# RG-LRU background pipeline: stage order, buffer depth and pacing against the gate projections

A Trainium2 kernel in Tile, reviewed for correctness before it was run.

## The reference

~~~python
import math
import jax, jax.numpy as jnp
from jax import lax
import numpy as np
D_MODEL = 1024
BATCH = 1
SEQ = 512
DEPTH = 1
N_META = 16
EPS = 1e-6
D_HY = 512
HY_GROUPS = 8
HY_SHORT = 3
HY_EMB = 33
HY_BANDS = (HY_EMB - 1) // 2
HY_FFN = 64
HY_TARGET = 1e-2
HY_DECAY_HI = 0.3
HY_DECAY_LO = 1.5
D_RG = 1024
RG_HEADS = 8
RG_HEAD_DIM = D_RG // RG_HEADS
RG_CONV = 4
RG_C = 8.0
PEER_HEADS = 8
N_KEYS = 128
N_EXPERTS = N_KEYS * N_KEYS
D_KEY = 256
D_HALF = D_KEY // 2
PEER_TOPK = 16
PEER_CHUNK = 16
D_IN = 3 * D_HY + 2 * D_RG + 2 * D_MODEL
kernel_name = 'hybrid_hyena_rglru_peer_encoder'
def rmsnorm(x, g):
    xf = x.astype(jnp.float32)
    y = xf * lax.rsqrt(jnp.mean(xf * xf, axis=-1, keepdims=True) + EPS)
    return (y * g.astype(jnp.float32)).astype(x.dtype)
def hyena_filter(L, w1, b1, w2, b2, w3, b3, freq):
    f32 = jnp.float32
    t = jnp.linspace(0.0, 1.0, L, dtype=f32)[:, None]
    w = (2.0 * math.pi / L) * jnp.arange(L, dtype=f32)[:, None]
    bands = jnp.linspace(1e-4, HY_BANDS - 1, HY_BANDS, dtype=f32)[None, :]
    z = jnp.concatenate([t, jnp.cos(bands * w), -jnp.sin(bands * w)], axis=-1)
    freq = freq.astype(f32)
    hdn = jnp.sin(freq[0] * (z @ w1.astype(f32) + b1.astype(f32)))
    hdn = jnp.sin(freq[1] * (hdn @ w2.astype(f32) + b2.astype(f32)))
    k = (hdn @ w3.astype(f32) + b3.astype(f32)).reshape(L, 2, D_HY)
    deltas = jnp.abs(jnp.linspace(math.log(HY_TARGET) / HY_DECAY_HI,
                                  math.log(HY_TARGET) / HY_DECAY_LO, D_HY, dtype=f32))
    k = k * jnp.exp(-t * deltas)[:, None, :]
    k_fwd, k_bwd = k[:, 0], k[:, 1]
    return jnp.concatenate([k_fwd, jnp.zeros((1, D_HY), f32), k_bwd[:0:-1]], axis=0)
def fft_long_conv(u, k_full, skip):
    L = u.shape[1]
    uf = u.astype(jnp.float32)
    U = jnp.fft.rfft(uf, n=2 * L, axis=1)
    K = jnp.fft.rfft(k_full, axis=0)
    y = jnp.fft.irfft(U * K[None], n=2 * L, axis=1)[:, :L]
    return (y + uf * skip.astype(jnp.float32)).astype(u.dtype)
def hyena_branch(hy_in, conv_w, conv_b, w1, b1, w2, b2, w3, b3, freq, skip, w_proj):
    B, L, _ = hy_in.shape
    hp = jnp.pad(hy_in, ((0, 0), (1, 1), (0, 0)))
    u = hp[:, 0:L] * conv_w[0] + hp[:, 1:L + 1] * conv_w[1] + hp[:, 2:L + 2] * conv_w[2] + conv_b
    x0, x1, v = u[..., :D_HY], u[..., D_HY:2 * D_HY], u[..., 2 * D_HY:]
    k_full = hyena_filter(L, w1, b1, w2, b2, w3, b3, freq)
    y = fft_long_conv(v * x1, k_full, skip) * x0
    return y @ w_proj
def rglru_direction(x, conv_w, conv_b, gate_w, gate_b, lam):
    B, L, _ = x.shape
    xp = jnp.pad(x, ((0, 0), (RG_CONV - 1, 0), (0, 0)))
    xc = conv_b + sum(xp[:, RG_CONV - 1 - j:RG_CONV - 1 - j + L] * conv_w[j] for j in range(RG_CONV))
    xh = xc.reshape(B, L, RG_HEADS, RG_HEAD_DIM)
    gates = jnp.einsum('blhi,ghij->gblhj', xh, gate_w).reshape(2, B, L, D_RG)
    gates = gates.astype(jnp.float32) + gate_b.astype(jnp.float32)[:, None, None, :]
    r = jax.nn.sigmoid(gates[0])
    i = jax.nn.sigmoid(gates[1])
    log_a = -RG_C * r * jax.nn.softplus(-lam.astype(jnp.float32))
    a = jnp.exp(log_a)
    mult = jnp.sqrt(-jnp.expm1(2.0 * log_a))
    mult = mult.at[:, 0].set(1.0)
    b = mult * i * xc.astype(jnp.float32)
    def combine(p, q):
        a1, b1 = p
        a2, b2 = q
        return a1 * a2, a2 * b1 + b2
    _, h = lax.associative_scan(combine, (a, b), axis=1)
    return h.astype(x.dtype)
def rglru_branch(rg_x, rg_g, conv_w, conv_b, gate_w, gate_b, lam, w_proj):
    h_f = rglru_direction(rg_x, conv_w[0], conv_b[0], gate_w[0], gate_b[0], lam[0])
    h_b = rglru_direction(rg_x[:, ::-1], conv_w[1], conv_b[1], gate_w[1], gate_b[1], lam[1])[:, ::-1]
    y = (h_f + h_b) * jax.nn.gelu(rg_g)
    return y @ w_proj
def peer(x, wq, keys, u_tab, v_tab):
    B, L, D = x.shape
    K = PEER_TOPK
    q = (x @ wq).reshape(B, L, PEER_HEADS, 2, D_HALF)
    s = jnp.einsum('blhpd,hpkd->blhpk', q, keys).astype(jnp.float32)
    ts, ti = lax.top_k(s, K)
    cand = ts[..., 0, :, None] + ts[..., 1, None, :]
    cs, ci = lax.top_k(cand.reshape(B, L, PEER_HEADS, K * K), K)
    e1 = jnp.take_along_axis(ti[..., 0, :], ci // K, axis=-1)
    e2 = jnp.take_along_axis(ti[..., 1, :], ci % K, axis=-1)
    experts = e1 * N_KEYS + e2
    g = jax.nn.softmax(cs, axis=-1).astype(x.dtype)
    nc = L // PEER_CHUNK
    hk = PEER_HEADS * K
    def to_chunks(a, last):
        return a.reshape(B, nc, PEER_CHUNK, last).transpose(1, 0, 2, 3).reshape(nc, B * PEER_CHUNK, last)
    xs = (to_chunks(x, D), to_chunks(experts.reshape(B, L, hk), hk), to_chunks(g.reshape(B, L, hk), hk))
    def chunk_fn(args):
        xt, et, gt = args
        act = jax.nn.gelu(jnp.einsum('td,tkd->tk', xt, u_tab[et])) * gt
        return jnp.einsum('tk,tkd->td', act, v_tab[et])
    out = lax.map(chunk_fn, xs)
    return out.reshape(nc, B, PEER_CHUNK, D).transpose(1, 0, 2, 3).reshape(B, L, D)
def setup_inputs(seed: int = 0) -> dict:
    key = jax.random.key(seed)
    ks = iter(jax.random.split(key, 40))
    f32 = jnp.float32
    def nrm(shape, scale):
        return jax.random.normal(next(ks), shape, f32) * scale
    L_TOT = SEQ + N_META
    x = nrm((BATCH, SEQ, D_MODEL), 1.0)
    meta = nrm((N_META, D_MODEL), 1.0)
    g_final = 1.0 + nrm((D_MODEL,), 0.02)
    g_mix = 1.0 + nrm((DEPTH, D_MODEL), 0.02)
    w_in = nrm((DEPTH, D_MODEL, D_IN), D_MODEL ** -0.5)
    b_gate = nrm((DEPTH, 2 * D_MODEL), 0.02)
    hy_conv_w = nrm((DEPTH, HY_SHORT, 3 * D_HY), HY_SHORT ** -0.5)
    hy_conv_b = nrm((DEPTH, 3 * D_HY), 0.02)
    hy_w1 = nrm((DEPTH, HY_EMB, HY_FFN), HY_EMB ** -0.5)
    hy_b1 = nrm((DEPTH, HY_FFN), 0.1)
    hy_w2 = nrm((DEPTH, HY_FFN, HY_FFN), HY_FFN ** -0.5)
    hy_b2 = nrm((DEPTH, HY_FFN), 0.1)
    hy_w3 = nrm((DEPTH, HY_FFN, 2 * D_HY), (HY_FFN * L_TOT / 4.0) ** -0.5)
    hy_b3 = nrm((DEPTH, 2 * D_HY), L_TOT ** -0.5)
    hy_freq = 1.0 + nrm((DEPTH, 2, HY_FFN), 0.02)
    hy_skip = nrm((DEPTH, D_HY), 1.0)
    hy_out = nrm((DEPTH, D_HY, D_MODEL), D_HY ** -0.5)
    rg_conv_w = nrm((DEPTH, 2, RG_CONV, D_RG), RG_CONV ** -0.5)
    rg_conv_b = nrm((DEPTH, 2, D_RG), 0.02)
    rg_gate_w = nrm((DEPTH, 2, 2, RG_HEADS, RG_HEAD_DIM, RG_HEAD_DIM), RG_HEAD_DIM ** -0.5)
    rg_gate_b = nrm((DEPTH, 2, 2, D_RG), 0.02)
    a_c = jax.random.uniform(next(ks), (DEPTH, 2, D_RG), f32, minval=0.9, maxval=0.999)
    a_base = a_c ** (1.0 / RG_C)
    rg_lambda = jnp.log(a_base) - jnp.log1p(-a_base)
    rg_out = nrm((DEPTH, D_RG, D_MODEL), D_RG ** -0.5)
    w_out = nrm((DEPTH, D_MODEL, D_MODEL), D_MODEL ** -0.5)
    g_ffn = 1.0 + nrm((DEPTH, D_MODEL), 0.02)
    peer_wq = nrm((DEPTH, D_MODEL, PEER_HEADS * D_KEY), D_MODEL ** -0.5)
    peer_keys = nrm((DEPTH, PEER_HEADS, 2, N_KEYS, D_HALF), D_HALF ** -0.5)
    peer_u = nrm((DEPTH, N_EXPERTS, D_MODEL), D_MODEL ** -0.5)
    peer_v = nrm((DEPTH, N_EXPERTS, D_MODEL), PEER_HEADS ** -0.5)
    return {'x': x, 'meta': meta, 'g_final': g_final, 'g_mix': g_mix, 'w_in': w_in, 'b_gate': b_gate,
            'hy_conv_w': hy_conv_w, 'hy_conv_b': hy_conv_b, 'hy_w1': hy_w1, 'hy_b1': hy_b1,
            'hy_w2': hy_w2, 'hy_b2': hy_b2, 'hy_w3': hy_w3, 'hy_b3': hy_b3, 'hy_freq': hy_freq,
            'hy_skip': hy_skip, 'hy_out': hy_out, 'rg_conv_w': rg_conv_w, 'rg_conv_b': rg_conv_b,
            'rg_gate_w': rg_gate_w, 'rg_gate_b': rg_gate_b, 'rg_lambda': rg_lambda, 'rg_out': rg_out,
            'w_out': w_out, 'g_ffn': g_ffn, 'peer_wq': peer_wq, 'peer_keys': peer_keys,
            'peer_u': peer_u, 'peer_v': peer_v}
def reference(x, meta, g_final, g_mix, w_in, b_gate, hy_conv_w, hy_conv_b, hy_w1, hy_b1, hy_w2, hy_b2,
              hy_w3, hy_b3, hy_freq, hy_skip, hy_out, rg_conv_w, rg_conv_b, rg_gate_w, rg_gate_b,
              rg_lambda, rg_out, w_out, g_ffn, peer_wq, peer_keys, peer_u, peer_v):
    B = x.shape[0]
    h = jnp.concatenate([jnp.broadcast_to(meta.astype(x.dtype)[None], (B, N_META, D_MODEL)), x], axis=1)
    s_hy = 3 * D_HY
    s_rx = s_hy + D_RG
    s_rg = s_rx + D_RG
    for l in range(DEPTH):
        n = rmsnorm(h, g_mix[l])
        proj = n @ w_in[l]
        y_hy = hyena_branch(proj[..., :s_hy], hy_conv_w[l], hy_conv_b[l], hy_w1[l], hy_b1[l], hy_w2[l],
                            hy_b2[l], hy_w3[l], hy_b3[l], hy_freq[l], hy_skip[l], hy_out[l])
        y_rg = rglru_branch(proj[..., s_hy:s_rx], proj[..., s_rx:s_rg], rg_conv_w[l], rg_conv_b[l],
                            rg_gate_w[l], rg_gate_b[l], rg_lambda[l], rg_out[l])
        gl = proj[..., s_rg:] + b_gate[l]
        merged = jax.nn.sigmoid(gl[..., :D_MODEL]) * y_hy + jax.nn.sigmoid(gl[..., D_MODEL:]) * y_rg
        h = h + merged @ w_out[l]
        h = h + peer(rmsnorm(h, g_ffn[l]), peer_wq[l], peer_keys[l], peer_u[l], peer_v[l])
    h = rmsnorm(h, g_final)
    return h[:, N_META:]
_drawn_inputs = setup_inputs
def setup_inputs(seed=0):
    import zlib
    import numpy as np
    out = dict(_drawn_inputs(seed))
    spreads = {}
    factors = {'g_final': 2.783, 'b_gate': 4.938, 'hy_freq': 5.827, 'rg_gate_b': 7.492}
    for name, (base, spread) in spreads.items():
        noise = np.random.default_rng([zlib.crc32(name.encode()), seed]).standard_normal(out[name].shape)
        drawn = base * np.exp(spread * noise) if base else spread * noise
        out[name] = __import__('jax').numpy.asarray(drawn.astype(out[name].dtype))
    for name, factor in factors.items():
        out[name] = (out[name] * factor).astype(out[name].dtype)
    return out
~~~

## The kernel before

This version deadlocked:

~~~text
DeadlockException: Deadlock detected!
Tile gb_3526 (needed by I-3527, InstActivation from kernel.py::428) is waiting for a slot of tag 'gg' of pool 'rx' (bufs=8); all of that tag's slots are held by gb_3134, gb_3203, gb_3270, gb_3353, gb_3430, gb_3462, gg_1763, gg_1805.
Tile wf_3579 (needed by I-3580, InstDMACopy from kernel.py::88) is waiting for a slot of tag 'wf' (without tag= or offset=, a tile's tag is its name) of pool 'wp' (bufs=3); all of that tag's slots are held by wf_3403, wf_3435, wf_3499.
Tile ps_hy_3581 (needed by I-3582, InstMatmult from kernel.py::78) is waiting for a slot of tag 'pp' of pool 'psf' (bufs=2); all of that tag's slots are held by ps_p_3437, ps_p_3501.
If the tiles on a line above must be live at the same time, raise bufs= for their tag or give some of them another tag.
  line 1248, in kernel: with tile.TileContext(nc) as tc:
~~~

Parts that the change does not touch are left out, as marked.

~~~python
import math
from contextlib import ExitStack
import numpy as np
import concourse.bass as bass
import concourse.tile as tile
from concourse import mybir
F32 = mybir.dt.float32
F16 = mybir.dt.float16
U32 = mybir.dt.uint32
AF = mybir.ActivationFunctionType
OP = mybir.AluOpType
AX = mybir.AxisListType
PSUM = bass.MemoryType.PSUM
DRAM = bass.MemoryType.DRAM
D = 1024
SEQ = 512
META = 16
L = SEQ + META
HL = L // 2
EPS = 1e-6
D_HY = 512
FFN = 64
NK = 128
TOPK = 16
MAGIC = 12582912.0
FN = 5
FC = 106
NF = FN * FC
EC = 88
NCAND = 50
TG = 64
TD = SEQ - TG
CH = 16
NCH = TD // CH
S_N = 64.0
S_W = 2048.0
S_K = 1024.0
S_C = 64.0
S_E = 16.0
S_Y = 4.0
S_YH = 16.0
S_HO = 1024.0
S_XC = 32.0
S_RGW = 512.0
S_YR = 16.0
S_M = 32.0
S_KEY = 512.0
S_G = 4096.0
S_P = 64.0
S_V = 128.0
VEC = {}
_o = 0
for _n, _c in (('g_mix', 8), ('g_ffn', 8), ('g_final', 8), ('b_gate', 16), ('hy_conv_w', 36), ('hy_conv_b', 12),
               ('hy_skip', 4), ('rg_conv_w', 64), ('rg_conv_b', 16), ('rg_gate_b', 32), ('rg_lambda', 16)):
    VEC[_n] = (_o, _c)
    _o += _c
NVEC = _o
class Kernel:
    def __init__(self, ctx, tc, a, out, dbg=None):
        self.ctx, self.tc, self.nc, self.a, self.out = ctx, tc, tc.nc, a, out
        self.dbg = dbg
        self.keep = ctx.enter_context(tc.tile_pool(name="keep", bufs=1))
        self.wp = ctx.enter_context(tc.tile_pool(name="wp", bufs=1))
        self.jobs = []
        self.loaded = {}
        self.ready = {}
        self.nl = 0
        self.evac = None
        self.nr = 0
    def dump(self, name, ap):
        if self.dbg is not None and name in self.dbg:
            self.nc.sync.dma_start(self.dbg[name], ap)
    def split(self, hi, lo, src, s):
        self.nc.scalar.activation(hi, src, AF.Copy, scale=s)
        self.nc.vector.scalar_tensor_tensor(lo, src, s, hi, op0=OP.mult, op1=OP.subtract)
    def mm3(self, ps, lh, ll, rh, rl, first, last):
        mm = self.nc.tensor.matmul
        mm(ps, lh, rh, start=first, stop=False)
        mm(ps, lh, rl, start=False, stop=False)
        mm(ps, ll, rh, start=False, stop=last)
    WF = 3
    RGP = 0.8
    WH = 4
    def w_load(self, upto):
        while self.nl <= min(upto, len(self.jobs) - 1):
            src, s, n, dst = self.jobs[self.nl]
            t = self.wp.tile([128, D], F32, name="wf", bufs=self.WF)
            self.nc.sync.dma_start(t[:, :n], src)
            self.loaded[self.nl] = t
            self.nl += 1
    def w_prep(self, upto):
        while self.nr <= min(upto, len(self.jobs) - 1):
            i = self.nr
            self.w_load(i)
            src, s, n, dst = self.jobs[i]
            t = self.loaded.pop(i)
            if dst is None:
                h = self.wp.tile([128, 2, D], F16, name="wh", bufs=self.WH)
                hi, lo = h[:, 0, :n], h[:, 1, :n]
                self.ready[i] = h
            else:
                hi, lo = dst()
                self.ready[i] = None
            self.split(hi, lo, t[:, :n], s)
            self.nr += 1
            self.w_load(i + self.WF)
    def w_get(self, i):
        self.w_prep(i + self.WH - 2)
        return self.ready.pop(i)
    def sumsq(self, pool, ps, x, n, c):
        nc = self.nc
        halves = 2 if n > 512 else 1
        w = n // halves
        sq = pool.tile([128, n], F32, name="sq", bufs=2)
# ... lines 115 to 117 left out
    def rsqrt_mean(self, pool, ps, n, y):
        nc = self.nc
        halves = 2 if n > 512 else 1
        ms = pool.tile([128, n], F32, name="ms")
        t = pool.tile([128, n], F32, name="rt")
# ... lines 123 to 128 left out
    def norm_apply(self, pool, tag, x, g, rs, dst, n):
        nc = self.nc
        prev = None
        for c in range(9):
            if c < 8:
                nt = pool.tile([128, n], F32, name="nt_" + g, tag=tag, bufs=2)
# ... lines 135 to 143 left out
    def sin_args(self, pool, ps, bias, freq):
        nc = self.nc
        arg = pool.tile([FFN, L], F32, name="arg", tag="arg", bufs=2)
        kk = pool.tile([FFN, L], F32, name="kk", tag="arg", bufs=2)
# ... lines 148 to 158 left out
    def filter_mlp(self, p, psum, layer, hs, h1, h2):
# ... lines 160 to 163 left out
        ps = psum.tile([128, 2, 512], F32, name="ps_f", tag="pg")
# ... lines 165 to 170 left out
    def filter_taps(self, p, psum, w3, h2, pq, dec):
        nc, a = self.nc, self.a
        wf = p.tile([FFN + 1, D_HY], F32, name="w3f")
# ... lines 174 to 176 left out
        def mms(j):
            n = min(FC, L - j * FC)
            ps = psum.tile([128, 2, 512], F32, name="ps_k", tag="pg")
# ... lines 180 to 183 left out
        def taps(j, ps):
            n = min(FC, L - j * FC)
            for s in range(2):
                kp = p.tile([FC, D_HY], F32, name="kp", bufs=4)
# ... lines 188 to 191 left out
                if j == 0:
                    nc.vector.tensor_tensor(kp[0:1], kp[0:1], kp0[0:1], OP.add)
                    nc.vector.tensor_scalar(kp[0:1], kp[0:1], 0.5, None, op0=OP.mult)
                    nc.vector.tensor_copy(kp0[0:1], kp[0:1])
                    self.split(pq[:n, 0, 0, j, :], pq[:n, 0, 1, j, :], kp0[:n], S_K)
                self.split(pq[:n, s, 0, j, :], pq[:n, s, 1, j, :], kp[:n], S_K)
        prev = None
        for j in range(FN):
# ... lines 200 to 206 left out
    def filter_dft(self, p, psum, hy, pq, kri):
        nc, a = self.nc, self.a
        kcs = []
        def load(f):
            if f < FN:
                kc = p.tile([FC, 2, 2, FN, FC], F16, name="kc", bufs=3)
                nc.sync.dma_start(kc, a["kdft"][f])
                kcs.append(kc)
        for f in range(2):
            load(f)
        yield
        for f in range(FN):
            load(f + 2)
            kc = kcs[f]
            ps = psum.tile([128, 2, 512], F32, name="ps_kf", tag="pg")
# ... lines 222 to 226 left out
            kr = hy.tile([FC, 2, D_HY], F32, name="kri", tag="kr", bufs=FN + 1)
            nc.scalar.activation(kr, ps[:FC], AF.Copy, scale=1.0 / (S_K * S_C))
            kri.append(kr)
            yield
    def flush_evac(self):
# ... lines 232 to 234 left out
    def proj(self, psum, full, evac, bg=()):
# ... lines 236 to 238 left out
        ps = psum.tile([128, 2, 512], F32, name="ps_p", tag="pp")
        n = self.n
        for c in range(8):
            lh, ll = w[:, 0, c * 128:(c + 1) * 128], w[:, 1, c * 128:(c + 1) * 128]
            if full:
                for x, y in ((lh, 0), (lh, 1), (ll, 0)):
                    for h in range(2):
                        nc.tensor.matmul(ps[:, h, :HL], x, n[:, y, c, h * HL:(h + 1) * HL],
                                         start=(c == 0 and x is lh and y == 0), stop=(c == 7 and x is ll))
            else:
                self.mm3(ps[:, 0, :], lh, ll, n[:, 0, c, META:], n[:, 1, c, META:], c == 0, c == 7)
        self.flush_evac()
# ... lines 251 to 253 left out
    def front(self, xt, acc):
        nc, tc, a, keep = self.nc, self.tc, self.a, self.keep
        ctx = ExitStack()
        psum = ctx.enter_context(tc.tile_pool(name="psf", bufs=2, space=PSUM))
        fr = ctx.enter_context(tc.tile_pool(name="fr", bufs=1))
        jobs = self.jobs
        w_in = a["w_in"]
        def add(src, s, n=D, dst=None):
            jobs.append((src, s, n, dst))
        p3 = {}
        for i in range(4):
# ... lines 265 to 274 left out
        for kind, i in seq[:3]:
            add(w_in[(12 if kind == "r" else 28) + i], S_W)
        for i in range(4):
            def d(i=i):
                v = p3["rgw"].rearrange("p s u j -> p s (u j)")
                return v[:, 0, i * D:(i + 1) * D], v[:, 1, i * D:(i + 1) * D]
            add(a["rg_gate_w"][:, i * D:(i + 1) * D], S_RGW, D, d)
        rgw_job = len(jobs) - 1
        for kind, i in seq[3:]:
            add(w_in[(12 if kind == "r" else 28) + i], S_W)
        for i in range(8):
            add(a["hy_out"][i], S_HO, 512)
            add(a["rg_out"][i], S_W)
        for i in range(8):
            add(a["w_out"][i], S_W)
        self.w0 = len(jobs)
        for i in range(4):
            jobs.append((a["wq"][i], S_W, D, None))
        for i in range(2):
            jobs.append((a["keys"][:, i * D:(i + 1) * D], S_KEY, D,
                         lambda i=i: (self.ksv[:, 0, i * D:(i + 1) * D], self.ksv[:, 1, i * D:(i + 1) * D])))
        for i in range(4, 16):
            jobs.append((a["wq"][i], S_W, D, None))
        self.u0 = len(jobs)
        for i in range(128):
            jobs.append((a["peer_u"][i], S_W, D, None))
        self.v0 = len(jobs)
        for i in range(128):
            jobs.append((a["peer_v"][i], S_V, D, None))
        self.vt = keep.tile([128, NVEC], F32, name="vt")
        self.ones = keep.tile([128, 128], F32, name="ones")
        nc.gpsimd.memset(self.ones, 1.0)
        n = fr.tile([128, 2, 8, L], F16, name="n", tag="n")
        self.n = n
        y_hy = fr.tile([128, 2, 4, SEQ], F16, name="y_hy")
        p2 = ctx.enter_context(ExitStack())
        hy = p2.enter_context(tc.tile_pool(name="hy", bufs=1))
        kri = []
        pf = ctx.enter_context(ExitStack())
        fp = pf.enter_context(tc.tile_pool(name="filt", bufs=1, side="right"))
        hs = fp.tile([FFN + 1, L + 2 * FFN + 4], F32, name="hs")
# ... lines 316 to 320 left out
        self.ident = keep.tile([128, 128], F32, name="ident")
        nc.sync.dma_start(self.ident, a["ident"])
        for name, shape, dt in (("iota", [128, 128], F16), ("iof", [128, NCAND], F32), ("sel", [128, 2, 128], F32),
                                ("fold", [128, TG], F32)):
            t = keep.tile(shape, dt, name=name)
            nc.gpsimd.dma_start(t, a[name])
            setattr(self, name, t)
        h1 = fp.tile([FFN, L], F32, name="h1")
        h2 = fp.tile([FFN + 1, L], F32, name="h2")
        pq = fp.tile([FC, 2, 2, FN, D_HY], F16, name="pq")
        dec = fp.tile([FC, FN, D_HY], F32, name="dec")
        w3 = fp.tile([FFN + 1, 2 * D_HY], F32, name="w3")
# ... lines 333 to 338 left out
        with tc.tile_pool(name="nrm", bufs=1, side="right") as np_:
            pn = psum.tile([128, 2, 512], F32, name="ps_n", tag="pp")
# ... lines 341 to 343 left out
            rs = np_.tile([128, L], F32, name="rs")
# ... lines 345 to 353 left out
        u = hy.tile([128, 4, L], F32, name="u")
        def conv3(ps, blk, dst, lo):
            pad = hy.tile([128, L + 2], F32, name="pad", bufs=2)
# ... lines 357 to 368 left out
        for i in range(4):
            pair = {}
            def ev_v(ps, i=i, pair=pair):
                pair["v"] = hy.tile([128, L], F32, name="vv", bufs=2)
                conv3(ps, 8 + i, pair["v"], 0)
            def ev_x(ps, i=i, pair=pair):
                xx = hy.tile([128, L], F32, name="xx", bufs=2)
                conv3(ps, 4 + i, xx, 0)
                nc.vector.tensor_tensor(u[:, i, :], pair["v"], xx, OP.mult)
            self.proj(psum, True, ev_v, (bg,) if i else ())
            self.proj(psum, True, ev_x, (bg,) if i else ())
            if i == 1:
                next(dft)
# ... lines 382 to 388 left out
        rx = ctx.enter_context(tc.tile_pool(name="rx", bufs=1, side="right"))
        xctx = ctx.enter_context(ExitStack())
        x0 = xctx.enter_context(tc.tile_pool(name="x0p", bufs=1, side="right")).tile([128, 4, SEQ], F32, name="x0")
# ... lines 392 to 396 left out
        def ev_gelu(ps):
            t = rx.tile([128, SEQ], F32, name="gg", bufs=8)
            nc.scalar.activation(t, ps[:, 0, :], AF.Gelu_apprx_tanh, scale=1.0 / (S_N * S_W))
            gelus.append(t)
        for i in range(8):
            self.proj(psum, False, ev_gelu, (bg, sp))
# ... lines 403 to 410 left out
        l3 = ctx.enter_context(tc.tile_pool(name="l3", bufs=1))
        rgw = l3.tile([128, 2, 32, 128], F16, name="rgw")
        p3["rgw"] = rgw
        y_rg = l3.tile([128, 2, 8, SEQ], F16, name="y_rg")
        with tc.tile_pool(name="ru", bufs=1, side="right") as ru:
            rgx = {}
            gts = [[], []]
            def ev_r(ps, h):
                t = ru.tile([128, L + 6], F32, name="rgx", bufs=4)
# ... lines 420 to 424 left out
            def ev_g(ps, o):
                t = l3.tile([128, SEQ], F32, name="ga", bufs=8) if o < 8 else \
                    rx.tile([128, SEQ], F32, name="gb", tag="gg", bufs=8)
                nc.scalar.activation(t, ps[:, 0, :], AF.Tanh, scale=0.5 / (S_N * S_W), bias=self.hbg[:, o:o + 1])
                gts[o // 8].append(t)
            bg = self.rglru(ru, psum, rgx, gelus, rgw, y_rg)
            for i, (kind, o) in enumerate(seq):
                if i == 2:
                    self.w_prep(rgw_job)
                if i == 3:
                    self.wi += 4
                b = (bg,) if i and int(i * self.RGP) > int((i - 1) * self.RGP) else ()
                if kind == "r":
                    self.proj(psum, True, lambda ps, o=o: ev_r(ps, o), b)
                else:
                    self.proj(psum, False, lambda ps, o=o: ev_g(ps, o), b)
            self.flush_evac()
# ... lines 442 to 444 left out
        mp = ctx.enter_context(tc.tile_pool(name="mp", bufs=1, side="right"))
        mg = fr.tile([128, 2, 8, SEQ], F16, name="mg", tag="n")
        for i in range(8):
            wh = self.w_get(self.wi)
            self.wi += 1
            ph = psum.tile([128, 2, 512], F32, name="ps_hy", tag="pp")
# ... lines 451 to 458 left out
            ma = mp.tile([128, SEQ], F32, name="ma", bufs=2)
            mb = mp.tile([128, SEQ], F32, name="mb", bufs=2)
            nc.vector.scalar_tensor_tensor(ma, gts[0][i], 1.0, ph[:, 0, :], op0=OP.add, op1=OP.mult)
            nc.vector.scalar_tensor_tensor(mb, gts[1][i], 1.0, ph[:, 1, :], op0=OP.add, op1=OP.mult)
            nc.vector.scalar_tensor_tensor(ma, ma, (S_W * S_YR) / (S_HO * S_YH), mb, op0=OP.mult, op1=OP.add)
            self.split(mg[:, 0, i, :], mg[:, 1, i, :], ma, 0.5 * S_M / (S_W * S_YR))
        self.dump("mg", mg)
        pn = psum.tile([128, 2, 512], F32, name="ps_n2", tag="pg")
        for i in range(8):
            w = self.w_get(self.wi)
            self.wi += 1
            ps = psum.tile([128, 2, 512], F32, name="ps_o", tag="pp")
# ... lines 471 to 478 left out
        self.rs2 = keep.tile([128, SEQ], F32, name="rs2")
# ... lines 480 to 482 left out
    def small_params(self):
        nc, keep = self.nc, self.keep
        self.hbg = keep.tile([128, 16], F32, name="hbg")
        nc.vector.tensor_scalar(self.hbg, self.vec('b_gate', 0, 16), 0.5, None, op0=OP.mult)
        self.hrb = keep.tile([128, 32], F32, name="hrb")
# ... lines 488 to 490 left out
        def t16(name):
            return keep.tile([128, 16], F32, name=name)
        ab, th, num, den, z, z2, s = (t16("sp%d" % i) for i in range(7))
        nc.vector.tensor_scalar(ab, lam, -1.0, None, op0=OP.mult)
        nc.vector.tensor_tensor(ab, ab, lam, OP.max)
        yield
        nc.scalar.activation(th, ab, AF.Tanh, scale=1.0 / 16)
        nc.vector.tensor_scalar(num, th, -1.0, 1.0, op0=OP.mult, op1=OP.add)
        nc.vector.tensor_scalar(den, th, 1.0, None, op0=OP.add)
        nc.vector.reciprocal(den, den)
        yield
# ... lines 502 to 523 left out
    def hyena_conv(self, psum, hy, u, x0, kri, y_hy):
        nc, tc, a = self.nc, self.tc, self.a
        with tc.tile_pool(name="hc", bufs=1, side="right") as p:
            ud = p.tile([EC, 2, 2, 3, NF], F16, name="ud")
            nc.sync.dma_start(ud, a["udft"])
            iv = p.tile([FC, 2, 2, FN, HL], F16, name="iv")
            nc.sync.dma_start(iv, a["idft"])
            eo = p.tile([EC, 2, 2, 3, D_HY], F16, name="eo")
            fold = []
            for i in range(4):
                f = p.tile([128, 2, HL], F32, name="fold", bufs=4)
                nc.vector.tensor_tensor(f[:, 0, :], u[:, i, HL:], u[:, i, HL - 1::-1], OP.add)
                nc.vector.tensor_tensor(f[:, 1, :], u[:, i, HL:], u[:, i, HL - 1::-1], OP.subtract)
                fold.append(f)
            yield
            def tr(s, j):
                pt = psum.tile([128, 2, 512], F32, name="ps_t", tag="pg")
                for i in range(4):
                    nc.tensor.transpose(pt[:EC, 0, i * 128:(i + 1) * 128], fold[i][:, s, j * EC:(j + 1) * EC],
                                        self.ident)
                return lambda: self.split(eo[:, s, 0, j, :], eo[:, s, 1, j, :], pt[:EC, 0, :], S_E)
            ri = []
            def fwd(f):
                ps = psum.tile([128, 2, 512], F32, name="ps_u", tag="pg")
# ... lines 548 to 552 left out
                def post():
                    t = p.tile([FC, 4, D_HY], F32, name="yt", bufs=1)
# ... lines 555 to 562 left out
                    rf = hy.tile([FC, 2, 2, D_HY], F16, name="ri", tag="kr", bufs=FN + 1)
                    for s in range(2):
                        self.split(rf[:, s, 0, :], rf[:, s, 1, :], t[:, 2 * s, :], S_Y / (S_E * S_C))
                    ri.append(rf)
                return post
            sc = 1.0 / (S_Y * S_C * 2 * L)
            def inv(i):
                cs = slice(i * 128, (i + 1) * 128)
                ps = psum.tile([128, 2, 512], F32, name="ps_y", tag="pg")
# ... lines 572 to 575 left out
                def post():
                    ye = p.tile([128, HL], F32, name="ye", bufs=1)
                    yv = p.tile([128, SEQ], F32, name="yv", bufs=1)
# ... lines 579 to 585 left out
                    nc.vector.tensor_tensor(yv, yv, x0[:, i, :], OP.mult)
                    self.split(y_hy[:, 0, i, :], y_hy[:, 1, i, :], yv, S_YH)
                return post
            post = None
            for k in range(6):
                nxt = tr(*divmod(k, 3))
                if post is not None:
                    post()
                post = nxt
                if k % 2 == 1:
                    yield
            post()
            post = None
            for f in range(FN):
                nxt = fwd(f)
                if post is not None:
                    post()
                post = nxt
                yield
            post()
            yield
            post = None
            for i in range(4):
                nxt = inv(i)
                if post is not None:
                    post()
                post = nxt
                yield
            post()
            yield
    def rglru(self, p, psum, rgx, gelus, rgw, y_rg):
        nc = self.nc
        units = [(h, d) for h in range(8) for d in range(2)]
        def conv(h, d):
            xc = p.tile([128, L], F32, name="xc", bufs=3)
            x = rgx[h]
            w0 = 32 * d
            def sh(j):
                o = 3 - j if d == 0 else 3 + j
                return x[:, o:o + L]
            nc.scalar.activation(xc, sh(0), AF.Identity, scale=self.vec('rg_conv_w', w0 + h),
                                 bias=self.vec('rg_conv_b', d * 8 + h))
            for j in (1, 2, 3):
                nc.vector.scalar_tensor_tensor(xc, sh(j), self.vec('rg_conv_w', w0 + j * 8 + h), xc,
                                               op0=OP.mult, op1=OP.add)
            return xc
        def gates(h, d, xs):
            out = []
            for g in range(2):
                ps = psum.tile([128, 2, 512], F32, name="ps_g", tag="pg")
                un = d * 16 + g * 8 + h
                lh, ll = rgw[:, 0, un, :], rgw[:, 1, un, :]
                for wi, (w, y) in enumerate(((lh, 0), (lh, 1), (ll, 0))):
                    for hf in range(2):
                        nc.tensor.matmul(ps[:, hf, :HL], w, xs[:, y, hf * HL:(hf + 1) * HL],
                                         start=wi == 0, stop=wi == 2)
                out.append(ps)
            return out
        def acts(h, d, ps):
            th = []
            for g in range(2):
                un = d * 16 + g * 8 + h
                t = p.tile([128, L], F32, name="th", bufs=3)
                nc.scalar.activation(t.rearrange("p (h w) -> p h w", h=2), ps[g][:, :, :HL], AF.Tanh,
                                     scale=0.5 / (S_XC * S_RGW), bias=self.hrb[:, un:un + 1])
                th.append(t)
            return th
        def unit(h, d, xc, th):
            dh = d * 8 + h
            av = p.tile([128, L], F32, name="av", bufs=5)
            tv = p.tile([128, L], F32, name="tv", bufs=5)
            ix = p.tile([128, L], F32, name="ix", bufs=5)
            nc.scalar.activation(av, th[0], AF.Exp, scale=self.spn[:, dh:dh + 1], bias=self.spn[:, dh:dh + 1])
            nc.scalar.activation(tv, th[0], AF.Tanh, scale=self.sp4[:, dh:dh + 1], bias=self.sp4[:, dh:dh + 1])
            nc.vector.scalar_tensor_tensor(ix, th[1], 1.0, xc, op0=OP.add, op1=OP.mult)
            a2 = p.tile([128, L], F32, name="a2", tag="th", bufs=3)
            nc.scalar.activation(a2, av, AF.Square)
            nc.vector.scalar_tensor_tensor(tv, a2, 1.0, tv, op0=OP.add, op1=OP.mult)
            return av, tv, ix
        def batch(h0, us):
            for n, (av, tv, ix) in enumerate(us):
                nc.scalar.activation(tv, tv, AF.Sqrt, scale=0.25)
                e = 0 if n % 2 == 0 else L - 1
                nc.gpsimd.memset(tv[:, e:e + 1], 0.5)
            out = []
            for k in range(2):
                hs = []
                for d in range(2):
                    av, tv, ix = us[2 * k + d]
                    nc.vector.tensor_tensor(ix, ix, tv, OP.mult)
                    hh = p.tile([128, L], F32, name="hh", bufs=3)
                    r = slice(None) if d == 0 else slice(L - 1, None, -1)
                    nc.vector.tensor_tensor_scan(hh[:, r], av[:, r], ix[:, r], 0.0, OP.mult, OP.add)
                    hs.append(hh)
                s = hs[0][:, META:]
                nc.vector.tensor_tensor(s, s, hs[1][:, META:], OP.add)
                nc.vector.tensor_tensor(s, s, gelus[h0 + k], OP.mult)
                yield
                self.split(y_rg[:, 0, h0 + k, :], y_rg[:, 1, h0 + k, :], s, S_YR)
        xc = {0: conv(*units[0])}
        yield
        gp = {}
        us = []
        bat = None
        for k in range(len(units) + 1):
            th = acts(*units[k - 1], gp.pop(k - 1)) if k else None
            if k < len(units):
                xs = p.tile([128, 2, L], F16, name="xs", bufs=2)
                self.split(xs[:, 0, :], xs[:, 1, :], xc[k], S_XC)
                gp[k] = gates(*units[k], xs)
            if k:
                us.append(unit(*units[k - 1], xc.pop(k - 1), th))
            if k + 1 < len(units):
                xc[k + 1] = conv(*units[k + 1])
            if bat is not None and next(bat, 0) == 0:
                bat = None
            if len(us) == 4:
                bat = batch(units[k - 4][0], us)
                us = []
            yield
        if bat is not None:
            for _ in bat:
                yield
    def pull(self, dve, act):
        b = self.bud
        b[0] = min(b[0], 0.0) + dve
        b[1] = min(b[1], 0.0) + act
        while min(b) > 0 and self.bgq:
            c = next(self.bgq[0], None)
            if c is None:
                self.bgq.pop(0)
            elif c == 0:
                break
            else:
                d, a = c if isinstance(c, tuple) else (c, 0.0)
                b[0] -= d
                b[1] -= a
    def peer(self, acc):
        nc, tc, a = self.nc, self.tc, self.a
        ctx = ExitStack()
        dr = ctx.enter_context(tc.tile_pool(name="dr", bufs=1, space=DRAM))
        gd = dr.tile([NCH, 128, 128, CH], F32, name="gd")
        sd = dr.tile([64, 128, 2, TD], F32, name="sd")
        xp = ctx.enter_context(tc.tile_pool(name="xp", bufs=1))
        self.xp = xp
        ks = xp.tile([128, 2, 16, 128], F16, name="ks")
        self.ksv = ks.rearrange("p s u j -> p s (u j)")
        w0, u0, v0 = self.w0, self.u0, self.v0
        x2 = xp.tile([128, 2, 8, SEQ], F16, name="x2")
        self.x2 = x2
        sctx = ctx.enter_context(ExitStack())
        psum = sctx.enter_context(tc.tile_pool(name="pss", bufs=1, space=PSUM))
        rctx = ctx.enter_context(ExitStack())
        sp = rctx.enter_context(tc.tile_pool(name="sp", bufs=1, side="right"))
        self.norm_apply(sp, "eq", lambda c: acc[:, c, :], 'g_ffn', self.rs2, x2, SEQ)
        self.dump("x2", x2)
        tv = xp.tile([128, 4, 16, TOPK], F32, name="tv")
        ti = xp.tile([128, 4, 16, TOPK], U32, name="ti")
        iota, iof, sel, fold = self.iota, self.iof, self.sel, self.fold
        qctx = ctx.enter_context(ExitStack())
        qp = qctx.enter_context(tc.tile_pool(name="qp", bufs=1))
        self.bgq = []
        def scores(h):
            t = qp.tile([128, 2, 4, 128], F32, name="sc", bufs=4)
            for pr in range(2):
                ps = psum.tile([128, 512], F32, name="ps_s", tag="t", bufs=2)
# ... lines 752 to 767 left out
        for i in range(16):
            w = self.w_get(w0 + i + (2 if i >= 4 else 0))
            ps = psum.tile([128, 512], F32, name="ps_q", tag="s", bufs=3)
            for c in range(8):
# ... lines 772 to 775 left out
            if i % 2 == 1 and i >= 3:
                h = i // 2 - 1
                self.bgq.append(half_topk(h, scores(h)))
            q[i] = qp.tile([128, 2, SEQ], F16, name="q", bufs=4)
            self.split(q[i][:, 0, :], q[i][:, 1, :], ps, 1.0 / S_W)
            if i >= 3:
                self.pull(3.2, 3.2)
        def last():
# ... lines 784 to 786 left out
            self.dump("ti", ti)
        self.bgq.append(last())
        route = self.routing(sp, psum, tv, ti, iota, iof, sel, gd)
        self.bgq.append(route)
        self.gidx = None
        self.gsteps = 0
# ... lines 793 to 796 left out
        def gload(b):
            if b < 16:
                gin[b] = vp.tile([128, NCH, 8, CH], F32, name="gin", bufs=2)
                nc.sync.dma_start(gin[b], gd[:, :, 8 * b:8 * b + 8, :].rearrange("c p e t -> p c e t"))
        def sload(b):
            if b < 64:
                sin[b] = vp.tile([128, 2, TD], F32, name="sin", bufs=4)
                nc.sync.dma_start(sin[b], sd[b])
        def pprep(e):
# ... lines 806 to 811 left out
            f = vp.tile([128, TD], F32, name="pf", bufs=2)
# ... lines 813 to 815 left out
            pt[e] = vp.tile([128, 2, TD], F16, name="pt", bufs=4)
# ... lines 817 to 819 left out
        def gelu(e, ps):
            if e % 2 == 0:
                gs[0] = xp.tile([128, 2, TD], F32, name="gs", bufs=3)
            nc.scalar.activation(gs[0][:, e % 2, :], ps[:, :TD], AF.Gelu_apprx_tanh, scale=1.0 / (S_N * S_W))
            if e % 2 == 1:
                self.dq.append((sd[e // 2], gs[0]))
        prev, credit = None, 0.0
        def spill():
            while self.dq:
                nc.sync.dma_start(*self.dq.pop(0))
        for e in range(128):
            w = self.w_get(u0 + e)
            spill()
            ps = psum.tile([128, 512], F32, name="ps_e", tag="s", bufs=3)
# ... lines 834 to 845 left out
            if vp is None and (route not in self.bgq or e == self.ROUTED):
# ... lines 847 to 850 left out
                vp = ctx.enter_context(tc.tile_pool(name="vp", bufs=1, side="right"))
# ... lines 852 to 863 left out
        po = ctx.enter_context(tc.tile_pool(name="pso", bufs=1, space=PSUM))
        ob = [po.tile([128, SEQ], F32, name="ob%d" % c) for c in range(8)]
        credit = 0.0
        rate = (2 * TG + 5 - self.gsteps) / 118
        for e in range(128):
            pprep(e + 2)
            w = self.w_get(v0 + e)
            pp = pt.pop(e)
            for c in range(8):
                self.mm3(ob[c][:, :TD], w[:, 0, c * 128:(c + 1) * 128], w[:, 1, c * 128:(c + 1) * 128],
# ... lines 874 to 887 left out
    PACE = (3.8, 3.8)
    ROUTED = 121
    VLAG = 4
    NA = 4
    NZ = 2
    NB = 0
    GRATE = 0.45
    LAG = 4
    GB = 4
    def gstep(self):
        self.gsteps += 1
        if next(self.gq[0], None) is None:
            self.gq.pop(0)
    def gather(self, table, j):
        r = self.xp.tile([128, D], F32, name="rows", bufs=self.GB)
# ... lines 903 to 905 left out
    def gather_setup(self, psum, sel, ef, w):
        nc, xp = self.nc, self.xp
        self.gg2 = xp.tile([128, TG], F32, name="gg2")
        self.dots = xp.tile([128, TG], F32, name="dots")
        self.xn = xp.tile([128, D], F32, name="xn")
        ps = psum.tile([128, 512], F32, name="ps_gi", tag="t", bufs=2)
# ... lines 912 to 916 left out
        gidx = xp.tile([128, TG], U32, name="gidx")
        nc.vector.tensor_copy(gidx, ps[:, 0:64])
        nc.vector.tensor_copy(self.gg2, ps[:, 64:128])
        xg = xp.tile([128, 8, 2, TG], F32, name="xg", tag="acc2")
# ... lines 921 to 924 left out
        for b in range(2):
            pt = psum.tile([128, 512], F32, name="ps_xn", tag="t", bufs=2)
# ... lines 927 to 933 left out
    def gather_u(self):
# ... lines 935 to 937 left out
        junk = self.xp.tile([128, D], F32, name="junk", tag="acc2")
        for j in range(TG):
            if j + self.GB - 1 < TG:
                rows.append(self.gather(self.a["peer_un"], j + self.GB - 1))
            nc.vector.scalar_tensor_tensor(junk, rows.pop(0), 1.0, self.xn, op0=OP.mult, op1=OP.mult,
                                           accum_out=self.dots[:, j:j + 1])
            yield 1.15
# ... lines 945 to 947 left out
    def gather_v(self):
        nc = self.nc
        self.acc2 = self.xp.tile([128, D], F32, name="acc2", tag="acc2")
        tab = self.a["peer_v"].rearrange("e p d -> (e p) d")
        rows = [self.gather(tab, j) for j in range(self.GB - 1)]
        for j in range(TG):
            if j + self.GB - 1 < TG:
                rows.append(self.gather(tab, j + self.GB - 1))
            r = rows.pop(0)
            if j == 0:
                nc.vector.tensor_scalar(self.acc2, r, self.dots[:, 0:1], None, op0=OP.mult)
            else:
                nc.vector.scalar_tensor_tensor(self.acc2, r, self.dots[:, j:j + 1], self.acc2,
                                               op0=OP.mult, op1=OP.add)
            yield 1.15
    def top16(self, p, s, v, ix, n):
        nc = self.nc
        s2 = p.tile([128, 128], F32, name="s2", bufs=2)
# ... lines 966 to 970 left out
    def routing(self, p, psum, tv, ti, iota, iof, sel, gd):
        nc = self.nc
        eT = {}
        def select(tt):
            idx = p.tile([128, 16, TOPK], F32, name="idx")
# ... lines 976 to 978 left out
            cd = p.tile([128, 8, NCAND], F32, name="cd")
            py = p.tile([128, 8, NCAND], F32, name="py")
# ... lines 981 to 992 left out
            cv = p.tile([128, 8, TOPK], F32, name="cv")
            ci = p.tile([128, 8, TOPK], U32, name="ci")
# ... lines 995 to 997 left out
            cif = p.tile([128, 8, TOPK], F32, name="cif")
            nc.vector.tensor_copy(cif, ci)
            ef = p.tile([128, 128], F32, name="ef")
            efv = ef.rearrange("p (h k) -> p h k", h=8)
            for h in range(8):
                eq = p.tile([128, TOPK, NCAND], F32, name="eq", bufs=2)
# ... lines 1004 to 1011 left out
            e12 = p.tile([128, 2, 128], F32, name="e12")
# ... lines 1013 to 1015 left out
            t = p.tile([128, 8, TOPK], F32, name="sm_t")
            w = p.tile([128, 8, TOPK], F32, name="sm_w")
            z = p.tile([128, 8], F32, name="sm_z")
# ... lines 1019 to 1032 left out
            pt = psum.tile([128, 512], F32, name="ps_r", tag="t", bufs=2)
# ... lines 1034 to 1036 left out
            et = p.tile([128, 4, 128], F32, name="et", bufs=2)
            gh = p.tile([128, 128], F16, name="gh", bufs=2)
# ... lines 1039 to 1054 left out
        def flush():
            if evac:
                evac.pop(0)()
            if not pend:
                return
            b, oh = pend.pop(0)
            ps = psum.tile([128, 4, 128], F32, name="ps_gt", tag="gt", bufs=3)
            for k in range(4):
                nc.tensor.matmul(ps[:, k, :], oh[:, k, 0, :], oh[:, k, 1, :], start=True, stop=False)
                nc.tensor.matmul(ps[:, k, :], oh[:, k, 0, :], oh[:, k, 2, :], start=False, stop=True)
            def ev():
                c, o = divmod(4 * b, CH)
                if o == 0:
                    st[c] = p.tile([128, 128, CH], F32, name="stg", bufs=3)
                nc.scalar.activation(st[c][:, :, o:o + 4].rearrange("p e t -> p t e"), ps, AF.Copy, scale=S_P / S_G)
                if o == CH - 4:
                    self.dq.append((gd[c].rearrange("p e t -> p (e t)"), st.pop(c).rearrange("p e t -> p (e t)")))
            evac.append(ev)
        def tokens(tt, na=self.NA):
            et = eT[tt]
            t0, n = TOK[tt]
            for b in range(n // 4):
                oh = p.tile([128, 4, 3, 128], F16, name="oh", bufs=self.LAG + 2)
                if na:
                    ab = p.tile([128, self.NA, 128], F16, name="ab", bufs=2)
                while late:
                    o2, k, b1, et2, t = late.pop(0)
                    for s in range(2):
                        nc.scalar.activation(o2[:, k, 1 + s, :], b1, AF.Copy, scale=et2[:, 2 + s, t:t + 1])
                if self.NB:
                    b1 = p.tile([128, 128], F16, name="b1", bufs=2)
                for k in range(4):
                    t = 4 * b + k
                    if k >= na:
                        nc.vector.tensor_scalar(oh[:, k, 0, :], iota, et[:, 1, t:t + 1], None, op0=OP.is_equal)
                    else:
                        nc.scalar.activation(ab[:, k, :], iota, AF.Abs, scale=-1.0, bias=et[:, 1, t:t + 1])
                    if k < self.NB:
                        nc.vector.tensor_scalar(b1, iota, et[:, 0, t:t + 1], None, op0=OP.is_equal)
                        late.append((oh, k, b1, et, t))
                        continue
                    nc.vector.scalar_tensor_tensor(oh[:, k, 1:3, :], iota[:, None, :].to_broadcast([128, 2, 128]),
# ... lines 1097 to 1099 left out
                if na:
                    nc.scalar.activation(oh[:, :na, 0, :], ab[:, :na, :], AF.Relu, scale=-1.0, bias=self.ones[:, 0:1])
                pend.append((t0 // 4 + b, oh))
                if len(pend) > self.LAG:
                    flush()
                yield (0.45 * (4 - self.NB) + 0.2 * self.NB + 0.17 * (4 - na),
                       0.75 + 0.6 * self.NB + (0.07 + 0.4 * na if na else 0.0))
        TOK = {0: (0, 128), 1: (128, 128), 2: (256, 128), 3: (384, TD - 384)}
        def both(x, y, r):
            c = 0.0
            for v in x:
                yield v
                c += r
                while c >= 1.0 and y is not None:
                    w = next(y, None)
                    if w is None:
                        y = None
                    else:
                        yield w
                    c -= 1.0
# ... lines 1120 to 1126 left out
        while late:
            o2, k, b1, et2, t = late.pop(0)
            for s in range(2):
                nc.scalar.activation(o2[:, k, 1 + s, :], b1, AF.Copy, scale=et2[:, 2 + s, t:t + 1])
# ... lines 1131 to 1133 left out
    def final(self, acc):
        nc, tc = self.nc, self.tc
        with tc.tile_pool(name="psn", bufs=1, space=PSUM) as psum, tc.tile_pool(name="fin", bufs=1) as p:
            pn = psum.tile([128, 2, 512], F32, name="pn")
            for c in range(8):
                self.sumsq(p, pn, acc[:, c, :], SEQ, c)
            rs = p.tile([128, SEQ], F32, name="rs3")
            self.rsqrt_mean(p, pn, SEQ, rs)
            for c in range(8):
                o = p.tile([128, SEQ], F32, name="o", bufs=4)
                nc.vector.scalar_tensor_tensor(o, acc[:, c, :], self.vec('g_final', c), rs, op0=OP.mult, op1=OP.mult)
                nc.sync.dma_start(self.out[c * 128:(c + 1) * 128, :], o)
def build(tc, a, out, dbg=None, stop=None):
    with ExitStack() as ctx:
        k = Kernel(ctx, tc, a, out, dbg)
        ctx.enter_context(tc.manual_schedule())
        xt = k.keep.tile([128, 8, L], F32, name="xt")
# ... lines 1151 to 1205 left out
def layout(i):
# ... lines 1207 to 1233 left out
    a["hy_small"] = np.concatenate(
        [c.pop("zt"), rows(i["hy_w1"][0]), rows(i["hy_w2"][0]), rows(hb),
         np.concatenate([i["hy_w3"][0], i["hy_b3"][0][None]], axis=0)], axis=1)
    a.update(c)
    return a
def kernel(**inputs):
# ... lines 1240 to 1244 left out
    for name, v in arrays.items():
        args[name] = nc.dram_tensor("in_" + name, v.shape, mybir.dt.from_np(v.dtype), kind="ExternalInput").ap()
    out = nc.dram_tensor("out_0", (D, SEQ), F32, kind="ExternalOutput").ap()
# ... lines 1248 to 1253 left out
~~~

## The change

The change splits the RG-LRU background generator into a deeper software pipeline. The fp16 split of a unit's convolution output is issued one step before the gate matmuls that read it, and the activations follow one step after those matmuls. TensorE should then find its operands ready instead of waiting on ScalarE and VectorE inside a step. The pace `RGP` goes to 1.0, so every projection after the first advances the generator and the `gelus` tiles are consumed in time for the `gb` tiles that reuse their slots; `xc` gains a fourth buffer for the longer lifetime.

~~~diff
--- before.py
+++ after.py
@@ -78,9 +78,9 @@
         mm(ps, lh, rh, start=first, stop=False)
         mm(ps, lh, rl, start=False, stop=False)
         mm(ps, ll, rh, start=False, stop=last)
     WF = 3
-    RGP = 0.8
+    RGP = 1.0
     WH = 4
     def w_load(self, upto):
         while self.nl <= min(upto, len(self.jobs) - 1):
             src, s, n, dst = self.jobs[self.nl]
@@ -616,9 +616,9 @@
     def rglru(self, p, psum, rgx, gelus, rgw, y_rg):
         nc = self.nc
         units = [(h, d) for h in range(8) for d in range(2)]
         def conv(h, d):
-            xc = p.tile([128, L], F32, name="xc", bufs=3)
+            xc = p.tile([128, L], F32, name="xc", bufs=4)
             x = rgx[h]
             w0 = 32 * d
             def sh(j):
                 o = 3 - j if d == 0 else 3 + j
@@ -683,25 +683,27 @@
                 yield
                 self.split(y_rg[:, 0, h0 + k, :], y_rg[:, 1, h0 + k, :], s, S_YR)
         xc = {0: conv(*units[0])}
         yield
-        gp = {}
+        gp, xq = {}, {}
         us = []
         bat = None
-        for k in range(len(units) + 1):
-            th = acts(*units[k - 1], gp.pop(k - 1)) if k else None
-            if k < len(units):
-                xs = p.tile([128, 2, L], F16, name="xs", bufs=2)
-                self.split(xs[:, 0, :], xs[:, 1, :], xc[k], S_XC)
-                gp[k] = gates(*units[k], xs)
-            if k:
-                us.append(unit(*units[k - 1], xc.pop(k - 1), th))
-            if k + 1 < len(units):
+        n = len(units)
+        for k in range(n + 2):
+            th = acts(*units[k - 2], gp.pop(k - 2)) if k >= 2 else None
+            if 1 <= k <= n:
+                gp[k - 1] = gates(*units[k - 1], xq.pop(k - 1))
+            if k < n:
+                xq[k] = p.tile([128, 2, L], F16, name="xs", bufs=2)
+                self.split(xq[k][:, 0, :], xq[k][:, 1, :], xc[k], S_XC)
+            if k >= 2:
+                us.append(unit(*units[k - 2], xc.pop(k - 2), th))
+            if k + 1 < n:
                 xc[k + 1] = conv(*units[k + 1])
             if bat is not None and next(bat, 0) == 0:
                 bat = None
             if len(us) == 4:
-                bat = batch(units[k - 4][0], us)
+                bat = batch(units[k - 5][0], us)
                 us = []
             yield
         if bat is not None:
             for _ in bat:
~~~

## The check

The check is the build for the chip, then a run in the instruction-level simulator with its race detector on. The run must end, and the outputs must be finite and agree with the reference within bounds. The ways it can end:

A. it passes
B. a data race: two accesses to the same memory (SBUF, PSUM or DRAM) that nothing orders, a PSUM bank conflict among them
C. a semaphore race: a wait that different increments can meet, or an increment or clear that is not ordered with a wait and can change what the wait sees
D. deadlock or hang: instructions wait on each other for ever, whether the build finds the cycle, the simulator stops, or the run times out
E. NaN or inf turns up in an output or on the way
F. wrong values: finite, but they differ from the reference by more than the check allows
G. a read of memory that was never written or still holds another tile's data, or an access out of bounds
H. the build refuses the kernel: no space, an operand or instruction that the hardware rules do not allow, or a check of the builder such as low-precision accumulation
I. the chip stops the program with an error

## The review, before the run

**Slots of tag `gg` (the old deadlock).** Eight `gelus` tiles fill the eight slots, so `gb` number m needs `gelus[m]` read earlier in program order.

In the deadlock report, `gb_3430` and `gb_3462` are 32 apart, one plain projection with no pull. That matches item 21, which 0.8 skips. The other gaps (64 to 83) each hold one projection plus one pull. So the `gb` tiles are items 16 to 23.

`proj` runs the previous item's evacuation through `flush_evac()`, and the pull is taken to follow it. At `RGP = 1.0`, item i is therefore evacuated after i pulls.

In the new generator pull 1 is `conv(0)` and pull j runs k = j−2. `us` fills at k = 5, 9, 13, 17. `batch` is first advanced one step later, so `gelus[0..7]` are read at pulls 8, 9, 12, 13, 16, 17, 20, 21. Pulls available are 16 to 23. The tightest are `gb` 6 (22 against 20) and `gb` 7 (23 against 21). The old numbers for `gb` 6 were 17 against 19, which reproduces the reported failure.

**`rgx` order and slots.** `conv(2h)` runs at pull 2h+1, so `rgx[h]` must come from item 2h or earlier. The list `seq` is not shown. Alternating r, g for sixteen items meets this exactly, with no slack; a g-first order would raise a KeyError. This place deserves the least trust. With four buffers, such an alternating list writes `rgx[4]` after 8 pulls and `rgx[0]` is last read at pull 2, which is safe.

**Generator end.** There are 1 + 18 + 2 = 21 yields, and 23 pulls are made. The pull in `proj` must tolerate exhaustion. That line is hidden, though its other generators suggest `next(b, None)`.

**PSUM tag `pg`.** Two slots of two banks each. In each step `acts(k-2)` reads both tiles before `gates(k-1)` writes new ones. The last pair is popped at k = 17. `ps_n2` comes later.

**`xs`, two buffers.** `gates(k-1)` reads `xq[k-1]`, then `xq[k]` is written. The slot it takes was last read by `gates(k-2)` one step earlier.

**`xc`, four buffers.** `unit(k-2)` reads its tile before `conv(k+1)` writes. Three tiles are live; three slots would already be enough.

**`av`, `tv`, `ix`, five buffers.** At k = 6 units 0 to 4 are live, five in all. The batch's first advance then frees two before `unit(5)`. Later batches repeat this, and each finishes at its third advance, before the next is created.

**`th`/`a2` and `hh`, three buffers.** Every tile they displace has its last reader earlier in program order.

**Indices.** `units[k - 5][0]` gives 0, 2, 4, 6 at k = 5, 9, 13, 17. `gp`, `xq` and `xc` keys exist when popped, including the tail k = 16 and 17. `n` in `batch` is a local, so the new outer `n` does not collide.

**Gate weights.** The first `gates` call is pull 3, inside projection 3. `self.w_prep(rgw_job)` runs before projection 2, so `rgw` is written first.

**Space.** `ru` grows by 2112 bytes to about 65.6 KB. With `keep` about 23 KB (if `acc` is a view of `xt`), `wp` 28.7, `fr` 25.1, `rx` 16.4 and `l3` 49.2, the sum is about 208,200 bytes. The Trainium skill's SBUF page gives about 208 KiB usable (212,992 bytes). It fits, with under 5 KB left for hidden tiles.

**Numerics and races.** The operations and operands are unchanged; only issue order moves. Tile orders the same reads and writes, including the GpSimd memset on `tv`. The remaining doubt is code after the old deadlock, which that build never got past.

Chances: A 86%, B 1%, C 1%, D 4%, E 1%, F 2%, G 1%, H 4%, I 0%.

Forecast: A

## The result

The version passed the check.

## Why

**The `gg` slots, which decided the earlier build.** The eight `gelus` tiles fill all eight slots of tag `gg`. Each `gb` tile therefore needs a slot that `batch` has released by reading `gelus[h0 + k]`.

In the old report six `gb` tiles hold slots and `gb_3526` waits, so the waiter is `gb` number 6 counting from 0. The 32-number gap from `gb_3430` to `gb_3462` fits the one skipped pull among items 17 to 23 (item 21). That places the `gb` tiles at items 16 to 23.

With `RGP = 0.8`, item 22 is evacuated after int(0.8 × 22) = 17 pulls. The old generator read `gelus[6]` at pull 19. So in code order the waiter, I-3527 on ScalarE, came first. The read that frees its slot came later, behind that batch's `Sqrt` on the same in-order ScalarE queue. I-3527 waited for that read, and the read waited for I-3527. The report's `wf` and `pp` waits come from later code, and they fit work stuck behind that queue.

Now the condition on `int(i * self.RGP)` is true for every i ≥ 1, so item i is evacuated after i pulls. The extra stage moves the reads to pulls 8, 9, 12, 13, 16, 17, 20 and 21, against 16 to 23 available. The smallest margin is two pulls.

The two edits pull in opposite directions, since the deeper pipeline alone makes the reads later. At 0.9 the new generator would have 19 pulls where `gelus[6]` needs 20, and by this count it would deadlock again (not run). By the same count the old generator at 1.0 would also clear these slots, with 22 against 19 (not run).

**Convolution input.** A faster pace tightens `x = rgx[h]`. `conv` of unit 2h runs at pull 2h+1, so `rgx[h]` must come from item 2h or earlier. An alternating r, g list meets this with no slack. The build raised no KeyError, so the real list meets it too.

**`av`, `tv`, `ix`.** At k = 6 `unit` writes the fifth set just before the first batch is advanced, so `bufs=5` is exact. With four, the `Exp` into `av` would sit on ScalarE ahead of the `Sqrt` that must run before any set is released, which is the same cycle (not run).

**PSUM tag `pg`.** Two slots serve two gate tiles. `acts(*units[k - 2], gp.pop(k - 2))` reads both before `gates(*units[k - 1], xq.pop(k - 1))` claims new ones.

**`xs` and `xc`.** `xs` tile k takes a slot last read by `gates` one step earlier. `unit` pops `xc[k-2]` before `conv` writes k+1, so three `xc` tiles are live in four slots.

**Pairing.** `th`, `gp` and `xc` all use k−2 where `unit` consumes them. A mixed index that raised no KeyError or IndexError could combine one unit's gates with another's convolution and give finite wrong values. The batch index is more forgiving: `units[k - 4][0]` left unchanged would still give heads 0, 2, 4, 6 (not run).

**Gate weights.** The first `gates` call is pull 3, in item 3, and `self.w_prep(rgw_job)` runs before item 2.

**Not settled.** No run separates the two edits. The contents of `seq` and the exact place of the pull in `proj` are inferred, though the old report and the pass agree with them. No run shows whether the extra stage saves time.

## On a chip

The pass gives no chip timing, so whether TensorE waits less is open. The ScalarE page of the Trainium skill says that activations are evaluated from piecewise cubics with a per-function error and that switching table sets costs time. How the mix of `Exp`, `Tanh`, `Square`, `Sqrt` and Gelu here behaves on silicon in accuracy and speed is therefore not shown.

## The review in hindsight

The forecast was right, and the pull count decided it: "The tightest are `gb` 6 (22 against 20) and `gb` 7 (23 against 21)." What makes the count trustworthy is that the same method was also turned on the old version. It gave 17 against 19 for the tile the report names, and it explained the short gap between `gb_3430` and `gb_3462`.

The review put least trust in the order of `seq`, which is where the faster pace leaves an alternating list no slack, and it named the exact condition the hidden list had to meet. The pass closed that point.

One thing was left unsaid. The review compared the new totals but did not separate the two edits, so it does not state that the deeper pipeline delays the last `gelus` reads by a pull and that the new pace covers both this delay and the old shortfall. The count was already there to show it. The space sum rested on an assumption about `acc`, marked as such, and the build accepted the kernel.

## What to carry to other kernels

When a background generator frees slots that foreground code claims, count for each claim how many pulls precede it and at which pull the freeing read is issued. Test the count first on a known deadlock. A pipeline stage added ahead of a freeing read can move that read to a later pull, so recount after any change of depth or pace. A faster pace also needs its own check that each input exists by the pull that reads it.
